# A change to a kernel

A Trainium2 kernel in Tile. Each change is traced through the code before it is run; then its result is given, and at the end why.

## The inputs

From the reference program:

~~~python
D_MODEL = 1024
BATCH = 1
SEQ = 512
DEPTH = 2
BLOCK_Q = 128
EPS = 1e-6
NEG_INF = -1e30
ROPE_THETA = 10000.0
MLA_HEADS = 8
MLA_Q_RANK = 256
MLA_KV_RANK = 128
MLA_NOPE = 64
MLA_ROPE = 32
MLA_QK = MLA_NOPE + MLA_ROPE
MLA_V = 64
SB_HEADS = 8
SB_DIM = 64
SB_WIDTH = SB_HEADS * SB_DIM
FOX_HEADS = 16
FOX_DIM = 64
FOX_WIDTH = FOX_HEADS * FOX_DIM
D_FF = ((8 * D_MODEL // 3 + 255) // 256) * 256
EVEN_IN = MLA_Q_RANK + MLA_KV_RANK + MLA_ROPE + 3 * SB_WIDTH
EVEN_OUT = MLA_HEADS * MLA_V + SB_WIDTH
ODD_IN = 3 * FOX_WIDTH + FOX_HEADS
ODD_OUT = FOX_WIDTH
DEPTH_2 = 1
N_MEM = 256
MLSTM_HEADS = 4
MLSTM_HEAD_DIM = D_MODEL // MLSTM_HEADS
MLSTM_DIM = MLSTM_HEADS * MLSTM_HEAD_DIM
MLSTM_CHUNK = 128
CONV_WIDTH = 4
SGU_GROUPS = 8
SGU_GROUP_DIM = D_MODEL // SGU_GROUPS
SGU_DIM = SGU_GROUPS * SGU_GROUP_DIM
SGU_CHUNK = 128
N_BRANCH = 2
IN_WIDTHS = (2 * MLSTM_DIM, MLSTM_DIM, MLSTM_DIM, MLSTM_HEADS, MLSTM_HEADS, SGU_DIM, SGU_DIM, N_BRANCH * D_MODEL)
def setup_inputs(seed=0):
    out = dict(first_inputs(seed))
    for name, value in second_inputs(seed + 1).items():
        if name != "x":
            out[name + "_2"] = value
    return out
def setup_inputs(seed=0):
    import zlib
    import numpy as np
    out = dict(_drawn_inputs(seed))
    spreads = {}
    factors = {'l0_mla_q_a_norm': 3.482,
     'l0_mla_q_norm': 2.677,
     'l0_mla_k_norm': 2.927,
     'norm_mix_g_2': 4.083,
     'b_gate_2': 8.0,
     'conv_b_2': 35.214,
     'mh_norm_g_2': 8.0,
     'sgu_norm_g_2': 5.923,
     'b_s_2': 5.2,
     'norm_x_g_2': 8.0,
     'norm_mem_g_2': 8.0,
     'norm_moe_g_2': 3.078,
     'b_rg_2': 29.988,
     'b_re_2': 19.912,
     'norm_f_g_2': 7.947}
    for name, (base, spread) in spreads.items():
        noise = np.random.default_rng([zlib.crc32(name.encode()), seed]).standard_normal(out[name].shape)
        drawn = base * np.exp(spread * noise) if base else spread * noise
        out[name] = __import__('jax').numpy.asarray(drawn.astype(out[name].dtype))
    for name, factor in factors.items():
        out[name] = (out[name] * factor).astype(out[name].dtype)
    return out
~~~

## The kernel

This version passes the check below. Parts that the changes do not touch are left out, as marked.

~~~python
from contextlib import ExitStack
import concourse.bass as bass
import concourse.tile as tile
from concourse import mybir
F32 = mybir.dt.float32
F32R = mybir.dt.float32r
BF = mybir.dt.bfloat16
I32 = mybir.dt.int32
U32 = mybir.dt.uint32
AF = mybir.ActivationFunctionType
ALU = mybir.AluOpType
AX = mybir.AxisListType
# ... lines 13 to 28 left out
class K:
    def __init__(self, ctx, tc, a, o):
# ... lines 31 to 34 left out
        self.rp = e(tc.tile_pool(name="rp", bufs=1))
        self.wstack = e(ExitStack())
        self.act = self.wstack.enter_context(tc.tile_pool(name="act", bufs=1))
        self.wp = self.wstack.enter_context(tc.tile_pool(name="wp", bufs=1))
        self.tstack = e(ExitStack())
        self.tmp = self.tstack.enter_context(tc.tile_pool(name="tmp", bufs=2))
        self.ps = e(tc.tile_pool(name="ps", bufs=4, space=PSUM))
        self.pt = e(tc.tile_pool(name="pt", bufs=2, space=PSUM))
# ... lines 43 to 58 left out
    def at(self):
        return self.pa.tile([128, 512], F32, name="at", tag="at")
    def mm(self):
        return self.ps.tile([128, 512], F32, name="mm", tag="mm")
    def tr(self):
        return self.pt.tile([128, 512], F32, name="tr", tag="tr")
    def wload(self, src, nk, C, raws=None):
        pieces = self.wpieces(src, nk, C, raws)
        p = next(pieces)
        for n in pieces:
            yield p
            p = n
        yield p
    def wraw(self, src, k0, nk, C, eng=None):
        n = min(max(1, 2048 // C), nk - k0)
        raw = self.rp.tile([128, 2048], F32, name="raw", tag="raw", bufs=2)
        (eng or self.nc.sync).dma_start(raw[:, : n * C].rearrange("p (k c) -> p k c", c=C), src[:, k0:k0 + n, :])
        return raw
    def wpieces(self, src, nk, C, raws=None):
# ... lines 78 to 80 left out
        for k0 in range(0, nk, kb):
            n = min(kb, nk - k0)
            raw = raws.pop(0) if raws else self.wraw(src, k0, nk, C)
            for s0 in range(0, n, max(1, kb // 2)):
                m = min(max(1, kb // 2), n - s0)
                hi = self.wp.tile([128, 1024], F32R, name="whi", tag="whi", bufs=4)
                lo = self.wp.tile([128, 1024], F32R, name="wlo", tag="wlo", bufs=4)
                rr = raw[:, s0 * C:(s0 + m) * C]
                nc.scalar.copy(hi[:, : m * C], rr)
                nc.vector.tensor_tensor(out=lo[:, : m * C], in0=rr, in1=hi[:, : m * C].bitcast(F32), op=ALU.subtract)
                h3 = hi[:, : m * C].rearrange("p (k c) -> p k c", c=C)
                l3 = lo[:, : m * C].rearrange("p (k c) -> p k c", c=C)
                for kk in range(m):
                    out.append((k0 + s0 + kk, h3[:, kk], l3[:, kk]))
                    if kk == m - 1:
                        yield out
# ... lines 97 to 99 left out
        mt(ps, ahi, bhi, start=start, stop=False)
        mt(ps, ahi, blo, start=False, stop=False)
        mt(ps, alo, bhi, start=False, stop=stop)
    def ws(self, *args, **kw):
        for _ in self.ws_steps(*args, **kw):
            pass
    def ws_steps(self, src, nk, C, hT, evac, N=512):
        nj = C // 128
        ps = [None] * nj
        for piece in self.wload(src, nk, C):
            for j in range(nj):
                if piece[0][0] == 0:
                    ps[j] = self.mm()
                for k, hi, lo in piece:
                    bh, bl = hT(k)
                    self.mm3(ps[j][:, :N], hi[:, j * 128:(j + 1) * 128], lo[:, j * 128:(j + 1) * 128], bh, bl, k == 0, k == nk - 1)
                if piece[-1][0] == nk - 1:
                    evac(j, ps[j])
                yield
    def narrow(self, src, hT, evac):
        nc = self.nc
        raw = self.rp.tile([128, 2048], F32, name="raw", tag="raw", bufs=2)[:, :256].rearrange("p (k c) -> p k c", c=32)
        both = self.wp.tile([128, 1024], F32R, name="whi", tag="whi", bufs=4)[:, :512].rearrange("p (k c) -> p k c", c=64)
        nc.sync.dma_start(raw, src)
        nc.scalar.copy(both[:, :, :32], raw)
        nc.vector.tensor_tensor(out=both[:, :, 32:], in0=raw, in1=both[:, :, :32].bitcast(F32), op=ALU.subtract)
        ps = self.mm()
        for k in range(8):
            for n in range(2):
                nc.tensor.matmul(ps[:64, :], both[:, k, :], hT(k)[n], start=k + n == 0, stop=k + n == 8)
        part = self.tmp.tile([128, D], F32, name="xn", tag="xn")[:64, :512]
        nc.scalar.copy(part, ps[:64, :])
        sel = self.tmp.tile([64, 36], F32, name="sel_n", tag="sel_n", bufs=1)
        nc.vector.tensor_reduce(out=sel[:, :32], in_=self.ident[:64, :64].rearrange("p (j f) -> p f j", f=32), op=ALU.add, axis=AX.X)
        nc.vector.tensor_copy(sel[:, 32:], sel[:, 4:8])
        ps = self.mm()
        nc.tensor.matmul(ps[:36, :], sel[:], part, start=True, stop=True)
        evac(0, ps)
    def ts(self, *args, **kw):
        for _ in self.ts_steps(*args, **kw):
            pass
    def ts_steps(self, src, nk, C, hT, evac, nt=4, first=False, last=False, whole=False, fine=False, bank=None, raws=None):
        ps = [None] * nt
        n = -(-nk // 2)
# ... lines 144 to 148 left out
        elif last and n > 2:
            sizes = [1] * (n - 3) + [3]
        pieces = self.wload(src, nk, C, raws)
        for size in sizes:
            group = [kk for _ in range(size) for kk in next(pieces)]
            for t in range(nt):
                if group[0][0] == 0:
                    ps[t] = (bank or self.mm)()
                for k, hi, lo in group:
                    ah, al = hT(k)
                    sl = slice(t * 128, (t + 1) * 128)
                    self.mm3(ps[t][:, :C], ah[:, sl], al[:, sl], hi, lo, k == 0, k == nk - 1)
                    if (whole or fine) and k % 2 and k != group[-1][0]:
                        yield
                if group[-1][0] == nk - 1:
                    evac(t, ps[t])
                yield
    def rstd(self, out, ss, n, act=False):
        nc = self.nc
        w = ss.shape[-1]
        P = ss.shape[0]
# ... lines 170 to 187 left out
    def bcast(self, src, n, name, pool=None, tag=None, eng=None, bufs=1):
        t = (pool or self.tmp).tile([128, n], F32, name=name, tag=tag or name, bufs=bufs)
        (eng or self.nc.gpsimd).dma_start(t[:], bass.AP(tensor=src.tensor, offset=src.offset, ap=[[0, 128], [1, n]]))
        return t
    def norm_tile(self, src, gb, n=D, act=True):
# ... lines 193 to 195 left out
        nc.scalar.activation(xn, src, AF.Square, accum_out=ss[:])
        rs = self.tmp.tile([128, 1], F32, name="rs", tag="rs", bufs=4)
        self.rstd(rs[:], ss[:], n, act)
        nc.vector.scalar_tensor_tensor(xn, src, rs[:], gb, op0=ALU.mult, op1=ALU.mult)
        return xn
    def split_out(self, ps, hi, lo):
        self.nc.scalar.copy(hi, ps)
        self.nc.vector.tensor_tensor(out=lo, in0=ps, in1=hi.bitcast(F32), op=ALU.subtract)
    def to_T(self, src, nk, hi, lo, t):
        nc = self.nc
        for k0 in range(0, nk, 4):
            m = min(4, nk - k0)
            pt = self.tr()
            for k in range(m):
                nc.tensor.transpose(pt[:, k * 128:(k + 1) * 128], src[:, (k0 + k) * 128:(k0 + k + 1) * 128], self.ident[:])
            p3 = pt[:, : m * 128].rearrange("p (k c) -> p k c", c=128)
            self.split_out(p3, hi[:, k0:k0 + m, t * 128:(t + 1) * 128], lo[:, k0:k0 + m, t * 128:(t + 1) * 128])
    def new_T(self, pool=None):
        hi = (pool or self.act).tile([128, 8, 512], F32R, name="hThi", tag="hThi")
        lo = (pool or self.act).tile([128, 8, 512], F32R, name="hTlo", tag="hTlo")
        return hi, lo
    def norm_T(self, gb, pinned=False, pool=None):
        hi, lo = self.new_T(pool)
        nc, xn = self.nc, {}
        if pinned:
            self.nc = Engines(nc, scalar=Pinned(self.nc.scalar, self.tc))
        with self.tc.high_priority(offset=500):
            for t in range(4):
                xn[t] = self.norm_tile(self.x[:, t, :], gb[:])
                if not pinned:
                    self.to_T(xn[t], 8, hi, lo, t)
                elif t > 0:
                    self.to_T(xn[t - 1], 8, hi, lo, t - 1)
            if pinned:
# ... lines 230 to 267 stand in the diff
                            sl = slice(t * 256, (t + 1) * 256)
                            for j in range(4):
                                js = slice(j * 128, (j + 1) * 128)
                                for k in range(8):
                                    bh, bl = hT(k)
                                    self.mm3(ps[j][:, sl], w0[k][0][:, js], w0[k][1][:, js], bh[:, sl], bl[:, sl], k == 0, k == 7)
                                if t == 1:
# ... lines 275 to 286 stand in the diff
                self.nc.vector.tensor_copy(out, src)
            else:
                self.nc.vector.tensor_scalar(out, src, scale, None, op0=ALU.mult)
        else:
            if scale is None:
                self.nc.scalar.copy(out, src)
            else:
                self.nc.scalar.mul(out, src, scale)
    def attn_steps(self, pool, pairs):
        nc = self.nc
        po = {}
        def logits(s):
            kp, q, k = pairs[s // 4][:3]
            i = s % 4
            n = (i + 1) * 128
            out = []
            for h in range(2):
                ps = self.at()
                nc.tensor.matmul(ps[:, :n], q(h)[:kp, i * 128:n], k(h)[:kp, :n], start=True, stop=False)
                nc.tensor.matmul(ps[:, i * 128:n], self.identb[:], self.mask_q[:], start=False, stop=True)
                nm = pool.tile([128, 1], F32, name="nm", tag="nm", bufs=4)
                nc.vector.tensor_reduce(out=nm[:], in_=ps[:, :n], op=ALU.max, axis=AX.X, negate=True)
                p = pool.tile([128, 512], F32, name="p", tag="p", bufs=3)
                l = pool.tile([128, 1], F32, name="l", tag="l", bufs=4)
                nc.scalar.activation(p[:, :n], ps[:, :n], AF.Exp, bias=nm[:], accum_out=l[:])
                nc.vector.reciprocal(l[:], l[:])
                nc.vector.tensor_scalar(p[:, :n], p[:, :n], l[:], None, op0=ALU.mult)
                out.append(p)
            return out
        def turn(s, ps):
            i = s % 4
            out = []
            for h, p in enumerate(ps):
                pt = self.tr()
# ... lines 321 to 324 left out
                self.copy(i + h, pT[:, :n], pt[:, :n])
                out.append(pT)
            return out
        def values(s, pTs):
            v, ohi, olo = pairs[s // 4][3:]
            i = s % 4
            if i == 0:
                po[s // 4] = self.mm()
            o = po[s // 4]
            for h, pT in enumerate(pTs):
                for b in range(i + 1):
                    nc.tensor.matmul(o[h * 64:(h + 1) * 64, i * 128:(i + 1) * 128], v(h, b), pT[:, b * 128:(b + 1) * 128], start=b == 0, stop=b == i)
            if i == 3:
                self.split_out(o[:], ohi, olo)
        n = 4 * len(pairs)
        p = logits(0)
        for s in range(n):
            yield s
            pn = logits(s + 1) if s + 1 < n else None
            yield s
            pT = turn(s, p)
            yield s
            values(s, pT)
            p = pn
    def sb_head(self, pool, q, k, v, po):
        nc = self.nc
        sps = {}
        for kb in (3, 2, 1, 0):
            n = 512 - kb * 128
            z = self.mm()
# ... lines 355 to 362 left out
            if kb < 3:
                nc.tensor.matmul(z[:, 128:256], self.nones[:], sps[kb + 1][:, :128], start=False, stop=False, skip_group_check=True)
            if kb < 2:
                late = sps[3][:, 128:256] if kb else sps[3][:, 256:]
                nc.tensor.matmul(z[:, 256:n], self.nones[:], late, start=False, stop=False, skip_group_check=True)
# ... lines 368 to 372 left out
            if n == 128:
                nc.tensor.matmul(z[:, :n], self.ntri[:], sp[:, :n], start=False, stop=True, skip_group_check=True)
            else:
# ... lines 376 to 378 left out
                nc.vector.tensor_tensor(out=spl[:, :n], in0=sp[:, :n], in1=sph[:, :n].bitcast(F32), op=ALU.subtract)
                nc.tensor.matmul(z[:, :n], self.ntri_r[:], sph[:, :n], start=False, stop=False, skip_group_check=True)
                nc.tensor.matmul(z[:, :n], self.ntri_r[:], spl[:, :n], start=False, stop=True, skip_group_check=True)
# ... lines 382 to 384 left out
            yield
        for kb in range(4):
            nc.tensor.matmul(po[:, kb * 128:], v(kb), sps[kb, "a"][:, :512 - kb * 128], start=kb == 0, stop=kb == 3)
    def sincos(self, pool, pos, keep, act):
# ... lines 389 to 392 left out
        for i, f in enumerate(INV_FREQ):
# ... lines 394 to 413 left out
    def rope(self, pool, x, t, H):
# ... lines 415 to 419 left out
        m = [pool.tile([128, H, 16], F32, name=f"rp{i}", tag=f"rp{i}", bufs=2) for i in range(4)]
# ... lines 421 to 424 left out
        g.tensor_tensor(out=r1, in0=m[0][:], in1=m[1][:], op=ALU.subtract)
        g.tensor_tensor(out=r2, in0=m[2][:], in1=m[3][:], op=ALU.add)
    def heads_T(self, src, H, w, dst, t, scale=None):
        nc = self.nc
        for h0 in range(0, H, 4):
            pt = self.tr()
            m = min(4, H - h0)
            for h in range(m):
                nc.tensor.transpose(pt[:w, h * 128:(h + 1) * 128], src[:, h0 + h, :], self.ident[:])
            self.copy(t, dst[:w, h0:h0 + m, t * 128:(t + 1) * 128], pt[:w, : m * 128].rearrange("p (h c) -> p h c", c=128), scale)
# ... lines 435 to 437 left out
    def even_(self):
        nc, a, tc = self.nc, self.a, self.tc
        ex = tc.tile_pool
# ... lines 441 to 446 left out
        for t in range(4):
# ... lines 448 to 450 left out
            if t in (1, 2):
                raws.append(self.wraw(a["w_a"], 4 * len(raws), 8, 416, sync))
# ... lines 453 to 466 left out
        with ex(name="e_act", bufs=1) as ea:
# ... lines 468 to 473 left out
            with ex(name="e_pre", bufs=1) as ep:
# ... lines 475 to 486 left out
                def ev_a(t, ps):
                    pj = ep.tile([128, 416], F32, name="pj", tag="pj", bufs=2)
                    nc.scalar.copy(pj[:], ps[:, :416])
# ... lines 490 to 495 left out
                self.ts(a["w_a"], 8, 416, hT, ev_a, first=True, raws=raws)
# ... lines 497 to 502 left out
                self.ws(a["w_sbk"], 8, 512, hT, lambda j, ps: self.copy(j, sk[:, j, :], ps[:]))
                turns = []
                for g in range(2):
                    def ev_uq(t, ps):
# ... lines 507 to 511 left out
                        nc.scalar.copy(x[:], p3)
# ... lines 513 to 517 left out
                        turns.append(lambda g=g: self.heads_T(x, 4, 96, mq[:, 4 * g:4 * g + 4], t, 96 ** -0.5))
                    uq = self.ts_steps(a["w_uq"][g], 2, 384, lambda k: (cqh[:, k], cql[:, k]), ev_uq, bank=self.at)
                    def ev_kv(t, ps):
# ... lines 521 to 525 left out
                        nc.scalar.copy(x[:, :, :64], p3)
# ... lines 527 to 533 left out
                        turns.append(lambda g=g: self.heads_T(x, 4, 96, mk[:, 4 * g:4 * g + 4], t))
                    ukv = self.ts_steps(a["w_ukv"][g], 1, 512, lambda k: (ckh[:, k], ckl[:, k]), ev_kv, bank=self.at)
                    if g == 0:
                        fill = self.ws_steps(a["w_sbq"], 8, 512, hT, ev_sq)
                    else:
                        fill = self.ts_steps(a["w_sbv"], 8, 512, hT, lambda t, ps: self.copy(t, sv[:, t, :], ps[:]))
                    for steps in (uq, ukv):
                        for _ in steps:
# ... lines 542 to 553 left out
            with ex(name="e_at", bufs=1) as ep:
                self.mark("e.attn")
                def pair(pr, o=(None, None)):
                    return (96, lambda h: mq[:, 2 * pr + h, :], lambda h: mk[:, 2 * pr + h, :],
                            lambda h, b: mv[:, b, (2 * pr + h) * 64:(2 * pr + h + 1) * 64], *o)
# ... lines 559 to 585 left out
    def odd(self):
# ... lines 587 to 589 left out
        with tc.tile_pool(name="o_act", bufs=1) as oa:
# ... lines 591 to 610 left out
            with tc.tile_pool(name="o_f", bufs=1) as of:
# ... lines 612 to 635 left out
            with tc.tile_pool(name="o_at", bufs=1) as ep:
                qk = {}
                def proj(b):
                    for n in "qk":
                        qk[n, b] = ep.tile([128, 4, 512], F32, name="f" + n, tag="f" + n, bufs=2)
                    def ev(t, ps):
# ... lines 642 to 648 left out
                        hs = slice(b * 4, b * 4 + 4)
                        nc.gpsimd.tensor_copy(x[:, 0:4, 64:65], dec[:, t, hs][:, :, None])
                        nc.gpsimd.tensor_copy(x[:, 4:8, 65:66], ndec[:, t, hs][:, :, None])
                        for i, (n, gg) in enumerate((("q", gq), ("k", gk))):
# ... lines 653 to 656 left out
                            src = pt[:66, :].rearrange("p (h c) -> p h c", c=128)
# ... lines 658 to 662 left out
                def pair(p):
                    b, o = p // 2, p % 4
                    oh, ol = (oh1, ol1) if p < 4 else (oh2, ol2)
                    return (66, lambda h: qk["q", b][:, 2 * (p % 2) + h, :], lambda h: qk["k", b][:, 2 * (p % 2) + h, :],
                            lambda h, kb: v[:, kb, (2 * p + h) * 64:(2 * p + h + 1) * 64], oh[:, o], ol[:, o])
# ... lines 668 to 682 left out
    def mixer(self):
# ... lines 684 to 689 left out
        with tc.tile_pool(name="m_act", bufs=1) as ma:
# ... lines 691 to 694 left out
            C = ma.tile([128, 4, 2, 257], F32, name="C", tag="C")
# ... lines 696 to 710 left out
            with tc.tile_pool(name="m_if", bufs=1) as mi:
# ... lines 712 to 733 left out
                def ev_if(j, ps):
# ... lines 735 to 743 left out
                    for c in range(4):
                        sl = slice(c * 128, (c + 1) * 128)
# ... lines 746 to 748 left out
                    for c in range(4):
                        sl = slice(c * 128, (c + 1) * 128)
# ... lines 751 to 939 left out
    def cross(self, n1, n2, n3):
        nc, a, tc = self.nc, self.a, self.tc
        tt = nc.vector.tensor_tensor
        with tc.tile_pool(name="x_act", bufs=1) as xa:
# ... lines 944 to 1003 left out
    def piece(self):
# ... lines 1005 to 1013 left out
        t = pool.tile([128, 2048], F32, name="raw", tag=tag, bufs=n)[:].rearrange("p (a b) -> p a b", a=2)
        p, r = self.order[self.next_piece - 1]
        src = self.a["e_w13"][p, r] if r < 8 else self.a["e_w2"][p, r - 8] if p < 15 else self.a["e_w2_last"][r - 8]
        self.nc.sync.dma_start(t.rearrange("p a b -> p (a b)"), src.rearrange("p a b -> p (a b)") if r < 8 else src.rearrange("p f h c -> p (f h c)"))
        self.pieces.append(t)
    def expert_regs(self, j):
        sl = lambda b: self.regs[0:1, b:b + 16][:, bass.ds(j, 1)]
        sp = [mybir.EngineType.SP]
        return (self.nc.values_load(sl(1), engines=sp, min_val=0, max_val=15),
                self.nc.values_load(sl(17), engines=sp, min_val=0, max_val=1))
# ... lines 1024 to 1032 left out
    def ring(self, n, name, pool=None, **kw):
        self.rings.append((n, pool or self.ctx.enter_context(self.tc.tile_pool(name=name, bufs=1, **kw)), name if pool else "ring"))
        for i in range(n):
            self.piece()
    def moe(self, out):
# ... lines 1038 to 1041 left out
        ts = nc.vector.tensor_scalar
# ... lines 1043 to 1058 left out
        slot = ma.tile([128, 4, E], F32, name="slot")
# ... lines 1060 to 1066 left out
        def gather(sel, early=()):
# ... lines 1068 to 1079 left out
            for k0 in range(0, 8, 2):
# ... lines 1081 to 1086 left out
                xe.append(xp.tile([128, 2, 256], F32, name="xe", tag="xe", bufs=4))
# ... lines 1088 to 1095 left out
        with tc.tile_pool(name="moe_r", bufs=1, side="right") as mr:
# ... lines 1097 to 1101 left out
            pair, part = T_([128, 36], "pair"), T_([128, 128], "part")
# ... lines 1103 to 1143 left out
            hs = {}
# ... lines 1145 to 1160 left out
            def first_max(v, r, m, q, j):
                shape = [128, r.stop - r.start, *q.shape[2:]]
                m, q, j = m[:, r], q[:, r], j[:, r]
                last = lambda x: x[:, :, :, None].to_broadcast(shape) if len(shape) == 4 else x.to_broadcast(shape)
# ... lines 1165 to 1218 left out
            xp = e(tc.tile_pool(name="moe_x", bufs=1, reuse_waits="tile"))
# ... lines 1220 to 1230 left out
            ex, pg, e2, dn = (jx, *(x[:, :, 0] for x in (gm, jg, v1)))
# ... lines 1232 to 1252 left out
        mp = e(tc.tile_pool(name="moe_w", bufs=1, side="right", reuse_waits="tile"))
# ... lines 1254 to 1257 left out
        def hidden(pg, pu, gs, r, n=1):
            sg = mp.tile([128, 512], F32, name="sg", tag="sgm", bufs=1)
            nc.scalar.activation(sg[:], pg[:], AF.Silu, scale=r)
            for c in range(n):
                sl = slice(c * 512 // n, (c + 1) * 512 // n)
                stt(sg[:, sl], sg[:, sl], gs, pu[:, sl], op0=ALU.mult, op1=ALU.mult)
            return sg
        def turn(sg, n=1):
            hT = mp.tile([128, 4, 128], F32, name="hT", tag="hT", bufs=1)
            flat = hT[:].rearrange("p f s -> p (f s)")
            for c in range(n):
                pt = self.mm()
                sl = slice(c * 512 // n, (c + 1) * 512 // n)
# ... lines 1271 to 1296 left out
        def quarters(y):
            sl, yh, yl = y
            return [(slice(sl.start + c, sl.start + c + 256), yh[:, c:c + 256], yl[:, c:c + 256]) for c in (0, 256)]
        def combine(sT, ys, wide=False):
            for sl, yh, yl in ys:
                for t in range(4):
# ... lines 1303 to 1307 left out
                    xs = self.x[:, t, sl]
                    tt(out=xs, in0=xs, in1=o, op=ALU.add)
                    yield t, sl
        def block_rows(j):
# ... lines 1312 to 1329 left out
            for i in range(2):
                xs = mp.tile([128, 512], F32, name="xs_j", tag=("yh", "yl")[i], bufs=1)
                ps = self.at()
                sl = slice(i * 512, (i + 1) * 512)
# ... lines 1334 to 1341 left out
                xe.append(xp.tile([128, 4, 128], F32, name="xe_j", tag="xe", bufs=4))
                tt(out=xe[i][:], in0=pt[:].rearrange("p (k s) -> p k s", s=128), in1=gc[:, k4, None].to_broadcast([128, 4, 128]), op=ALU.mult)
            return (xe,) + scatter(lambda t: sel[:, t, :], lambda t: gj[:, t, :], 2)
        def block(rows, weights):
            xe, sT, gs = rows
            pg, pu = self.mm(), self.mm()
# ... lines 1348 to 1352 left out
            sg = hidden(pg, pu, gs[:, 0:1], gs[:, 1:2])
            hT = turn(sg)
            ys = []
            for i in range(2):
                py = self.mm()
                w = weights(4 + i)[:].rearrange("p a (b c) -> p (a b) c", c=512)
                for f in range(4):
                    pe.matmul(py[:], hT[:, f, :], w[:, f], start=f == 0, stop=f == 3)
                ys.append(split_y(i, py))
            return sT, ys
        def split():
# ... lines 1364 to 1368 left out
            ts(few[:, 0], to2[:, :, 0], 32.0, 32.0, op0=ALU.is_le, op1=ALU.mult)
            stt(few[:, 0], to2[:, :, 1], 64.0, few[:, 0], op0=ALU.is_gt, op1=ALU.mult)
            nc.vector.memset(few[:, 0, :2], 0.0)
            ts(c2[:, :, 0], few[:, 0], -1.0, 64.0, op0=ALU.mult, op1=ALU.add)
            ts(c2[:, :, 1], few[:, 0], 64.0, None, op0=ALU.add)
            ts(regs[:, 33:49], few[:, 0], 1 / 32, None, op0=ALU.mult)
            ts(few[:, 1], rowi[:].to_broadcast([128, h]), 32.0, 1 / 32, op0=ALU.is_lt, op1=ALU.mult)
# ... lines 1376 to 1383 left out
            ts(w2, s2, 1.0, 64.0, op0=ALU.is_ge, op1=ALU.mult)
            ts(w[:, :, h:], s2, 64.0, -128.0, op0=ALU.is_gt, op1=ALU.mult)
            tt(out=s2, in0=s2, in1=w2, op=ALU.add)
            tt(out=s2, in0=s2, in1=w[:, :, h:], op=ALU.add)
        def further():
# ... lines 1389 to 1392 left out
            tt(out=cum, in0=tot[:], in1=cap[:], op=ALU.subtract)
            ts(nb, cum, 0.0, None, op0=ALU.is_gt)
# ... lines 1395 to 1400 left out
            ts(ej, ej, float(E - 1), 1.0, op0=ALU.min, op1=ALU.add)
            nc.vector.tensor_copy(obj[:, :, 0], ej)
            tt(out=nb, in0=cum, in1=nb, op=ALU.subtract)
# ... lines 1404 to 1407 left out
            tt(out=bj, in0=io[:, :16], in1=bj, op=ALU.subtract)
            stt(cj, bj, 128.0, cj, op0=ALU.mult, op1=ALU.add)
            ts(obj[:, :, 1], cj, -128.0, None, op0=ALU.add)
            nc.vector.tensor_copy(regs[:, 0:1], cum[:, E - 1:E])
            ts(regs[:, 1:17], ej, -1.0, None, op0=ALU.add)
            ts(regs[:, 17:33], regs[:, 1:17], 1, None, op0=ALU.bitwise_and)
            ts(regs[:, 1:17], regs[:, 1:17], 1, None, op0=ALU.logical_shift_right)
        def take():
            w = self.pieces.pop(0)
            return w
        def quad(Q):
            sel = ma.tile([128, 4, 2, 128], F32R, name="sel", tag="sel", bufs=1)
            for t in range(4):
                for p in range(2):
                    c0 = 4 * Q + 2 * p
                    ts(sel[:, t, p], io[:], slot[:, t, c0:c0 + 1], None, op0=ALU.is_equal)
                    stt(sel[:, t, p], io[:], slot[:, t, c0 + 1:c0 + 2], sel[:, t, p].bitcast(F32), op0=ALU.is_equal, op1=ALU.add)
            return sel, gather(lambda t: sel[:, t].rearrange("p a s -> p (a s)"))
        def pair(P, sel):
            sT, gs = scatter(lambda t: sel[:, t, P % 2], lambda t: gparts[:, t, P, :], 3)
            if P < 2:
                nc.vector.tensor_copy(gs[T:, 0:1], gs[T:, 1:2])
            else:
                ts(gs[:, 1:2], gs[:, 1:2], gs[:, 0:1], second[:, P:P + 1], op0=ALU.subtract, op1=ALU.mult)
                tt(out=gs[:, 0:1], in0=gs[:, 0:1], in1=gs[:, 1:2], op=ALU.add)
            return sT, gs
        def parts(P):
            if P < 2:
                return [(0, T, slice(0, 1)), (T, T, slice(1, 2))]
            x = nc.values_load(regs[0:1, 33 + P:34 + P], engines=[mybir.EngineType.PE], min_val=0, max_val=1)
            return [(0, 32, bass.ds(x, 1)), (32, 32, slice(0, 1)), (64, 32, slice(1, 2)), (96, 32, slice(1, 2))]
        last = iter(())
        def over():
            ws = [self.place() for _ in range(2)]
            n_over = nc.values_load(regs[0:1, 0:1], min_val=0, max_val=15)
            with tc.For_i(0, n_over, 1) as j:
# ... lines 1444 to 1448 left out
                for _ in self.finish(combine(sT, quarters(ys[0]) + quarters(ys[1])), 0):
                    pass
        for P in range(16):
            Q, pr = P // 2, P % 2
            if P == 15:
                norm = self.final(out, pe, fc, ones)
                next(norm)
            self.mark(f"moe{Q}.{pr}")
            runs = parts(P)
            pg, pu = self.mm(), self.mm()
            for k in range(8):
                if k == 1 or pr and k == 5:
                    for _ in range(4):
                        next(last, None)
                if not pr and k == (3 if P else 1):
                    for _ in range(3):
                        next(steps, None)
                w = take()
                for o, c in ((pg, 0), (pu, 512)):
# ... lines 1468 to 1470 left out
                if P == 15 and k in (1, 2):
                    next(norm)
                if P == 0 and k == 6:
                    cols = pair(0, sel)
            sT, gs = cols
            sg = hidden(pg, pu, gs[:, 0:1], gs[:, 2:3], 1 + P // 15)
            if pr and Q < 7:
                xe = next(steps)
            if not pr:
                for _ in last:
                    pass
            hT = turn(sg, 1 + P // 15)
            if not pr:
                cols = pair(P + 1, sel)
            if P == 15:
                self.table("natural_log_exp_and_others")
            if pr and Q < 7:
                next(steps)
                cols = pair(P + 1, sel)
# ... lines 1490 to 1494 left out
            for q in range(4):
                if P < 15:
                    if q % 2 == 0:
                        py = self.mm()
# ... lines 1499 to 1503 left out
                    if q % 2:
                        ys.append(split_y(q // 2, py))
                else:
                    py = self.mm()
# ... lines 1508 to 1512 left out
                    self.split_out(py[:, :256], *y)
                    for _ in done:
                        pass
                    done = self.finish(combine(sT, [(slice(q * 256, q * 256 + 256), *y)], True), q)
            for _ in done:
                pass
            last = combine(sT, ys[::-1], True) if P < 15 else iter(())
# ... lines 1520 to 1523 left out
    def place(self):
        n, pool, tag = self.rings[0]
        return pool.tile([128, 2, D], F32, name="ring", tag=tag, bufs=n)
    def final(self, out, pe, gain, ones):
        nc, mp = self.nc, self.mp
        self.o_ss = mp.tile([128, 4, 4], F32, name="fss")
        self.tmp = mp
# ... lines 1531 to 1534 left out
        gb = self.place()
# ... lines 1536 to 1538 left out
        yield
        for i in range(2):
            ps, sl = self.at(), slice(i * 512, (i + 1) * 512)
            pe.matmul(ps[:], ones[:], diag[:, sl], start=True, stop=True)
            self.copy(i, self.o_gb[:, sl], ps[:])
            yield
    def finish(self, steps, i):
        nc, ss = self.nc, self.o_ss
        tt = nc.vector.tensor_tensor
        for n, (t, sl) in enumerate(steps):
            i += n in (4, 8, 12)
            xs, scr = self.x[:, t, sl], self.o_scr[:, t * 256:(t + 1) * 256]
            if i == 3 and t > 1:
                nc.vector.scalar_tensor_tensor(scr, xs, 1.0, xs, op0=ALU.mult, op1=ALU.mult, accum_out=ss[:, i, t:t + 1])
            else:
                nc.scalar.activation(scr, xs, AF.Square, accum_out=ss[:, i, t:t + 1])
            if i < 3:
                nc.gpsimd.tensor_tensor(out=self.o_rows[t][:, sl], in0=xs, in1=self.o_gb[:, sl], op=ALU.mult)
# ... lines 1557 to 1560 left out
            if i == 3 and t % 2:
                r = slice(t - 1, t + 1)
# ... lines 1563 to 1575 left out
            yield
    def out_proj(self, w, hi, lo, done=(0, 0), between=None):
        self.mark("out_proj")
        for half in range(2):
            if half and between:
                between()
            for _ in self.out_steps(w, hi, lo, half, done[half], 8 - done[half], last=half == 1):
                pass
    def out_steps(self, w, hi, lo, half, k0, n, **kw):
        def ev(t, ps):
            xs = self.x[:, t, half * 512:(half + 1) * 512]
            self.nc.vector.tensor_tensor(out=xs, in0=xs, in1=ps[:], op=ALU.add)
        return self.ts_steps(w[half][:, k0:k0 + n], n, 512, lambda k: (hi[k0 + k], lo[k0 + k]), ev, **kw)
TWO_PI = 6.283185307179586
PI_LO = 3.1415925
ROUND = 12582912.0
CW = [6.28125, 0.0019350051879882812, 3.0199159819e-07]
INV_FREQ = [1.0, 0.5623413324356079, 0.3162277638912201, 0.17782793939113617, 0.10000000149011612, 0.05623413249850273,
            0.03162277489900589, 0.017782794311642647, 0.009999999776482582, 0.005623413249850273, 0.003162277629598975,
            0.0017782794311642647, 0.0010000000474974513, 0.000562341301701963, 0.0003162277571391314, 0.00017782794020604342]
def pack(i):
    import numpy as np
    w = {}
    def blk(m, c):
        k, f = m.shape
        return np.ascontiguousarray(m.reshape(k // 128, 128, f // c, c).transpose(2, 1, 0, 3))
    win = i["l0_w_in"]
    w["w_a"] = blk(win[:, :416], 416)[0]
    w["w_sbq"] = blk(win[:, 416:928], 512)[0]
    w["w_sbk"] = blk(win[:, 928:1440], 512)[0]
    w["w_sbv"] = blk(win[:, 1440:], 512)[0]
    w["w_uq"] = blk(i["l0_mla_w_q_up"], 384)
    u = i["l0_mla_w_kv_up"].reshape(128, 2, 4, 2, 64).transpose(0, 1, 3, 2, 4).reshape(128, 1024)
    w["w_ukv"] = blk(u, 512)
    for l in ("l0", "l1"):
# ... lines 1611 to 1617 stand in the diff
    w["m_w_qk"] = blk(win[:, :2048], 512)
    w["m_w_v"] = blk(win[:, 2048:3072], 512)
    w["m_w_o"] = blk(win[:, 3072:4096], 512)
    w["m_w_if"] = blk(np.pad(win[:, 4096:4104], ((0, 0), (0, 24))), 32)[0]
    w["m_w_u"] = blk(win[:, 4104:5128], 512)
    w["m_w_sv"] = blk(win[:, 5128:6152], 512)
    w["m_w_g"] = blk(win[:, 6152:], 512)
    w["m_w_out"] = blk(i["w_out_2"][0], 512)
    w["m_conv_w"] = np.ascontiguousarray(i["conv_w_2"][0].reshape(4, 16, 128).transpose(2, 1, 0))
    w["m_conv_b"] = np.ascontiguousarray(i["conv_b_2"][0].reshape(16, 128).T)
    w["m_w_sT"] = np.ascontiguousarray(i["w_s_2"][0].transpose(2, 0, 1))
    w["m_b_sT"] = np.ascontiguousarray(i["b_s_2"][0].T)
    w["m_b_if"] = np.ascontiguousarray(i["b_if_2"])
    w["m_b_gate"] = np.ascontiguousarray(i["b_gate_2"])
    w["m_norm_mix"] = np.ascontiguousarray(i["norm_mix_g_2"])
    w["m_mh_norm"] = np.ascontiguousarray(i["mh_norm_g_2"])
    w["m_sgu_norm"] = np.ascontiguousarray(i["sgu_norm_g_2"])
    w["x_w_q"] = blk(i["w_xq_2"][0], 512)
    w["x_w_k"] = blk(i["w_xkv_2"][0][:, :1024], 512)
    w["x_w_v"] = blk(i["w_xkv_2"][0][:, 1024:], 512)
    w["x_w_o"] = blk(i["w_xo_2"][0], 512)
    w["x_mem"] = np.ascontiguousarray(i["mem_2"])
    w["x_norm_x"] = np.ascontiguousarray(i["norm_x_g_2"])
    w["x_norm_mem"] = np.ascontiguousarray(i["norm_mem_g_2"])
    w["e_norm_c"] = np.ascontiguousarray(i["norm_moe_g_2"].reshape(8, 128).T)
    w["norm_f_c"] = np.ascontiguousarray(i["norm_f_g_2"].reshape(8, 128).T)
    w["e_b"] = np.concatenate([i["b_rg_2"][0], i["b_re_2"][0]])
    w["e_w_r"] = blk(np.concatenate([i["w_rg_2"][0], i["w_re_2"][0]], 1), 36)[0]
    w13 = np.stack([i["w1_2"][0], i["w3_2"][0]], 2).reshape(16, 2, 8, 128, 1024)
    w["e_w13"] = np.ascontiguousarray(w13.transpose(0, 2, 3, 1, 4))
    w2 = i["w2_2"][0].reshape(16, 2, 2, 2, 128, 2, 512)
    w["e_w2"] = np.ascontiguousarray(w2.transpose(0, 5, 2, 4, 3, 1, 6)).reshape(16, 4, 128, 2, 2, 512)
    w["e_w2_last"] = np.ascontiguousarray(i["w2_2"][0][30:].reshape(2, 4, 128, 4, 256).transpose(3, 2, 1, 0, 4))
    win = i["l1_w_in"]
    w["w_fqk"] = blk(np.stack([win[:, :1024].reshape(1024, 4, 256), win[:, 1024:2048].reshape(1024, 4, 256)], 2).reshape(1024, 2048), 512)
    w["w_fv"] = blk(win[:, 2048:3072], 512)
    w["w_f"] = blk(np.pad(win[:, 3072:], ((0, 0), (0, 16))), 32)[0]
    for n in ("l1_fox_f_bias", "l1_fox_q_norm", "l1_fox_k_norm", "x", "positions", "l0_attn_norm", "l0_mla_q_a_norm", "l0_mla_kv_a_norm", "l0_mla_q_norm", "l0_mla_k_norm", "l0_ffn_norm", "l1_attn_norm", "l1_ffn_norm"):
        w[n] = np.ascontiguousarray(i[n])
    return w
def build(ctx, tc, a, out):
    k = K(ctx, tc, a, out)
    k.even()
    k.ffn(a["l0_ffn_norm"], a["l0_w_gu"], a["l0_w_dn"], own=True)
# ... lines 1662 to 1666 left out
def kernel(**inputs):
    import numpy as np
    import concourse.bacc as bacc
    from concourse.bass_utils import run_bass_kernel_spmd
    arrays = pack({n: np.asarray(v) for n, v in inputs.items()})
# ... lines 1672 to 1678 left out
~~~

## The check

Each version is built for the chip and then run in the instruction-level simulator with its race detector on. The run must end, and the outputs must be finite and agree with the reference within bounds. A version can fail by a data race, a semaphore race, a deadlock, NaN or inf, wrong values, a read of memory that it has not written, or a refusal by the build. The simulator fills memory that was never written with NaN and refuses most reads of bytes that still belong to an earlier tile. Tile gives a tile its slot at its first write; tiles of one tag take their slots in the order in which the code first writes them, while other ready work may be reordered; a deadlock over slots is found when the kernel is built. The race detector takes semaphore waits and drains, with what follows from them, as order. Queue order serves between TensorE's matmuls and transposes, except in the row-tile case below; on another engine it does not order a compute instruction's write after an earlier compute instruction's read, whatever the distance. It also counts as data races, when nothing orders them, two engines on one PSUM bank and 32-partition quadrant, reads included; two matmuls from different row tiles of one tiling mode into one bank and quadrant; and two Pool instructions in which different Q7 cores both read or both write the same 16 partitions, the cores being counted from each operand's start partition. A wait on an engine's compute instruction covers its earlier compute instructions. Most reads of SBUF or PSUM bytes last written under another tensor's name are refused, padding included.

## Change 1, to the kernel above

~~~diff
--- before.py
+++ after.py
@@ -230,38 +230,93 @@
                 self.to_T(xn[3], 8, hi, lo, 3)
         self.nc = nc
         return lambda k: (hi[:, k], lo[:, k])
+    SEVEN = ((2, (0,), 0, True, False, 0, 0, 1),
+             (4, (0, 1), 1, True, False, 1, 2, 1),
+             (5, (0, 1, 3), 0, False, False, 1, 0, -1),
+             (6, (3,), 1, False, True, 1, 0, 1),
+             (3, (1, 3), 0, False, False, 1, 2, -1),
+             (0, (2,), 2, True, True, 0, 0, 1),
+             (1, (0, 1, 2, 3), 0, False, True, 0, 2, 1))
+    def forms_of(self, src, b0, b1, ring):
+        nc = self.nc
+        def load(blocks, p0, m):
+            w = ring.pop(0)
+            ring.append(w)
+            w = w[:, : m * 512].rearrange("p (k c) -> p k c", c=512)
+            for i, b in enumerate(blocks):
+                s = src[b][:, p0:p0 + m]
+                if i:
+                    nc.gpsimd.dma_start(w, s, accum_op=ALU.add)
+                else:
+                    nc.sync.dma_start(w, s)
+            return w
+        todo = [(f[1], p0, min(2, b1 - p0)) for f in self.SEVEN for p0 in range(b0, b1, 2)]
+        ahead = [load(*todo.pop(0)) for _ in range(len(ring) - 1)]
+        yield
+        while ahead:
+            if todo:
+                ahead.append(load(*todo.pop(0)))
+            yield ahead.pop(0)
+    def seven(self, forms, weights):
+        nc = self.nc
+        n = len(forms)
+        chains = [[bank(), bank()] for bank in (self.mm, self.at, self.tr)]
+        for form, _, c, start, stop, half, tokens, sign in self.SEVEN:
+            ps = chains[c]
+            for p0 in range(0, n, 2):
+                m = min(2, n - p0)
+                src = next(weights)
+                hi = self.wp.tile([128, 1024], F32R, name="whi", tag="whi", bufs=4)
+                lo = self.wp.tile([128, 1024], F32R, name="wlo", tag="wlo", bufs=4)
+                h3, l3 = (w[:, : m * 512].rearrange("p (k c) -> p k c", c=512) for w in (hi, lo))
+                nc.scalar.copy(h3, src)
+                nc.vector.tensor_tensor(out=l3, in0=src, in1=h3.bitcast(F32), op=ALU.subtract)
+                for t in range(2):
+                    sl = slice(t * 128, (t + 1) * 128)
+                    for k in range(m):
+                        ah, al = (f[:, form, sl] for f in forms[p0 + k])
+                        for i, (x, y) in enumerate(((ah, h3), (ah, l3), (al, h3))):
+                            nc.tensor.matmul(ps[t][:], x, y[:, k], start=start and p0 + k + i == 0, stop=stop and p0 + k == n - 1 and i == 2, skip_group_check=True)
+                    if p0 + m == n:
+                        xs = self.x[:, tokens + t, half * 512:(half + 1) * 512]
+                        nc.vector.tensor_tensor(out=xs, in0=xs, in1=ps[t][:], op=ALU.add if sign > 0 else ALU.subtract)
     def ffn(self, g, wgu, wdn, own=False):
         nc = self.nc
         gb = self.bcast(g, D, "gb")
         with self.tc.tile_pool(name="ff", bufs=1) as fp:
             def pair():
-                return (fp.tile([128, 512], F32R, name="fhi", tag="fhi", bufs=13),
-                        fp.tile([128, 512], F32R, name="flo", tag="flo", bufs=13))
+                return [fp.tile([128, 7, 256], F32R, name=n, tag=n, bufs=4) for n in ("fhi", "flo")]
             w0 = []
-            for k0 in (0, 4):
-                raw = self.rp.tile([128, 2048], F32, name="raw", tag="raw", bufs=2)
-                nc.sync.dma_start(raw[:].rearrange("p (k c) -> p k c", c=512), wgu[0][:, k0:k0 + 4, :])
-                for k in range(4):
-                    hi, lo = pair()
-                    self.split_out(raw[:, k * 512:(k + 1) * 512], hi[:], lo[:])
-                    w0.append((hi, lo))
+            for k in range(8):
+                if k % 4 == 0:
+                    raw = self.rp.tile([128, 2048], F32, name="raw", tag="raw", bufs=2)
+                    nc.sync.dma_start(raw[:].rearrange("p (k c) -> p k c", c=512), wgu[0][:, k:k + 4, :])
+                if k % 3 == 0:
+                    both = [w[:].rearrange("p f c -> p (f c)") for w in pair()]
+                w0.append([w[:, k % 3 * 512:k % 3 * 512 + 512] for w in both])
+                self.split_out(raw[:, k % 4 * 512:k % 4 * 512 + 512], *w0[-1])
             hT = self.norm_T(gb, pool=fp if own else None)
-            for (b0, b1) in ((0, 6), (6, 11)):
-                hs = []
+            ring = []
+            for (b0, b1) in ((0, 4), (4, 8), (8, 11)):
+                forms = []
+                weights = self.forms_of(wdn, b0, b1, ring)
                 for b in range(b0, b1):
-                    pg = {}
+                    q = fp.tile([128, 7, 256], F32, name="q", tag="q", bufs=1)
                     def evac(j, ps):
+                        o = q[:, 2:4] if j % 2 == 0 else q[:, 0:2]
+                        o = o.rearrange("p f c -> p (f c)")
                         if j < 2:
-                            sg = fp.tile([128, 512], F32, name="sg", tag="sg", bufs=3)
-                            nc.scalar.activation(sg[:], ps[:], AF.Silu)
-                            pg[j] = sg
+                            nc.scalar.activation(o, ps[:], AF.Silu)
                             return
-                        sg = pg[j - 2]
+                        nc.vector.tensor_tensor(out=o, in0=o, in1=ps[:], op=ALU.mult)
+                        if j == 2:
+                            return
                         hi, lo = pair()
-                        nc.vector.tensor_tensor(out=sg[:], in0=sg[:], in1=ps[:], op=ALU.mult)
-                        nc.scalar.copy(hi[:], sg[:])
-                        nc.vector.tensor_tensor(out=lo[:], in0=sg[:], in1=hi[:].bitcast(F32), op=ALU.subtract)
-                        hs.append((hi, lo))
+                        for o, x, y, op in ((4, 3, 1, ALU.subtract), (5, 4, 2, ALU.subtract), (3, 2, 3, ALU.subtract), (6, 0, 5, ALU.add)):
+                            nc.vector.tensor_tensor(out=q[:, o], in0=q[:, x], in1=q[:, y], op=op)
+                        for o in (slice(0, 3), slice(3, 7)):
+                            self.split_out(q[:, o], hi[:, o], lo[:, o])
+                        forms.append((hi, lo))
                     if b == 0:
                         ps = [self.mm() for _ in range(4)]
                         for t in range(2):
@@ -275,12 +330,12 @@
                                     evac(j, ps[j])
                     else:
                         self.ws(wgu[b], 8, 512, hT, evac)
-                nk = 2 * (b1 - b0)
-                for half in range(2):
-                    def evac2(t, ps):
-                        xs = self.x[:, t, half * 512:(half + 1) * 512]
-                        nc.vector.tensor_tensor(out=xs, in0=xs, in1=ps[:], op=ALU.add)
-                    self.ts(wdn[half][:, 2 * b0:2 * b1, :], nk, 512, lambda k: (hs[k][0][:], hs[k][1][:]), evac2, last=b0 > 0 and half == 1)
+                    if b == b0:
+                        if b == 0:
+                            tiles = [(self.act if own else fp).tile([128, 8, 512], F32, name="ring" + n, tag=n) for n in ("hThi", "hTlo")]
+                            ring += [t[:, i:i + 2].rearrange("p k c -> p (k c)") for t in tiles for i in range(0, 8, 2)]
+                        next(weights)
+                self.seven(forms, weights)
     def copy(self, i, out, src, scale=None):
         if i % 2:
             if scale is None:
@@ -1611,7 +1666,7 @@
         g, u = i[l + "_w_gate"], i[l + "_w_up"]
         gu = np.stack([g.reshape(1024, 11, 256), u.reshape(1024, 11, 256)], 2).reshape(1024, 11 * 512)
         w[l + "_w_gu"] = blk(gu, 512)
-        w[l + "_w_dn"] = blk(i[l + "_w_down"], 512)
+        w[l + "_w_dn"] = np.ascontiguousarray(i[l + "_w_down"].reshape(11, 2, 128, 2, 512).transpose(1, 3, 2, 0, 4)).reshape(4, 128, 11, 512)
         o = i[l + "_w_o"] if l == "l1" else i[l + "_w_o"].reshape(2, 4, 128, 1024).transpose(1, 0, 2, 3).reshape(1024, 1024)
         w[l + "_w_o"] = blk(o, 512)
     win = i["w_in_2"][0]
~~~

### Trace

1. The diff, hunk by hunk.
 - `SEVEN`: table of (form, weight blocks, chain, start, stop, output half, token base, sign).
 - `forms_of`: a generator that loads weight blocks into `ring` slices with `nc.sync.dma_start`, and adds further blocks with `nc.gpsimd.dma_start(w, s, accum_op=ALU.add)`.
 - `seven`: six PSUM banks (two `mm`, two `at`, two `tr`), `whi`/`wlo` tiles, and updates of `self.x`.
 - `ffn`: `fhi`/`flo` become [128, 7, 256] with bufs=4, `w0` is packed three to a pair, and new `q` (bufs=1) replaces `sg`. Blocks run in passes (0,4), (4,8), (8,11).
 - The tail: `ring` is cut from two tiles of tags `hThi`/`hTlo`, then `next(weights)` and `self.seven`.
 - `pack`: `_w_dn` becomes [4, 128, 11, 512].

2. Which weight block is which? `reshape(11, 2, 128, 2, 512).transpose(1, 3, 2, 0, 4)` gives (k half, column half, partition, b, c). So src[0]=B11, src[1]=B12, src[2]=B21, src[3]=B22, each [128, 11, 512]. `src[b][:, p0:p0+m]` is [128, m, 512], matching `w`. No shape disagrees.

3. Which activation is in which slot? `ws` gives j=0,1 for gate halves and j=2,3 for up halves. Even j goes to `q[:, 2:4]`, so slot 2 = A11 (tokens 0–255) and slot 3 = A21. Odd j goes to `q[:, 0:2]`, so slot 0 = A12 and slot 1 = A22. At j=3 the loop computes q4=A21−A22=D, q5=D−A11, then q3=A11−A21 in place after q4 used the old q3, and q6=A12+D−A11. All seven slots are written before `split_out` reads 0:3 and 3:7.

4. Does the algebra give the product? Chain 0 after the first row is A11·B11, which goes to C11.
 - Chain 0 after row 3 adds (D−A11)(B11+B12+B22) and is subtracted from C12. Chain 1 after row 4 is D(B11+B12)+(A12+D−A11)B22 and is added to C12. The sum is A11·B12+A12·B22, correct.
 - C22 receives chain 1 after row 2, D(B11+B12), minus chain 0 after row 5, which has (A11−A21)(B12+B22) added. The result is A21·B12+A22·B22, correct.
 - C11 also gets A12·B21 from chain 2, correct.
 - C21 gets chain 0 after row 7: A21·B11−A22(B11+B12+B22)+A22(B11+B12+B21+B22) = A21·B11+A22·B21, correct.
 Signs, halves and token bases 0 and 2 agree with `self.x[:, tokens + t, ...]`. Sums of up to four fp32 blocks add little rounding.

5. Do the accumulation flags hold? `start=start and p0 + k + i == 0` is true once per chain and bank, on rows 1, 2 and 6. Rows 3, 4, 5 and 7 have start=False, so the matmul adds where the written bit is set. The Trainium skill's PSUM page says the bits change only by TensorE, clear per bank and quadrant, and permits a synchronised read in mid group. Each `ps[t]` has its own bank, so no other group's start clears it. VectorE reads `ps[t]` before the next row's matmuls write it; Tile tracks both on one tile and makes the matmul wait. `skip_group_check=True` is passed on every matmul. Closed.

6. Can the bank slots deadlock? `seven` holds two of four `mm`, both `tr` and two `at`. The `pa` count is in left-out lines; `ps` and `pt` take six of eight banks, and `logits` holds two `at` tiles per call. The next `ws` needs four `mm`, first written after the chains in code order, and the chains are released by their last VectorE read, which needs no later tile. No cycle.

7. Does the generator count match? At `forms_of(...)` nothing runs; the body begins at `next(weights)`, after `ring` holds 2×4 = 8 slices of 1024. Pass (0,4): 7×2 = 14 loads, seven ahead into slices 0–6, then yield. The first `next` in `seven` loads slice 7 and yields slice 0. The second loads slice 0 again, by when the copy and subtract that read slice 0 are traced, so Tile waits on them. The last seven calls only drain. `seven` calls 7×2 = 14 times. Pass (8,11): p0=8 with m=2, then 10 with m=1; `seven` has p0=0 with m=2, then 2 with m=1. Equal, and with m=1 only the 512 written columns are read.

8. Are the accumulating DMAs legal and ordered? Accumulate is tied to GpSimd, and both ends are fp32, so no cast. The Trainium skill's DMA page warns that an accumulate beside another access of the same bytes loses writes and needs the earlier DMA's semaphore. For (0,1,2,3), one sync write and three Pool accumulates name the same `w`. Each is a write to the same tile bytes, so Tile records write-after-write between each pair and read-after-write to the ScalarE copy. Tile's clocks cover software and hardware DMA as separate processors and generate every wait. Closed by that tracking.

9. Do `fhi`/`flo` slots suffice? `w0` takes pairs at k=0, 3, 6, offsets up to 1536 of 1792. The form pair of b=0 takes slot 4; b=1 to 3 reuse the three `w0` slots, whose last readers are the b=0 matmuls. b=4 waits for the first form's release by the traced `seven`. Pass maximum is four. `q` is freed by `split_out` before the next block's j=0, and `evac` is called within its own iteration.

10. Ring placement. With `own`, `hT` lives in `fp` and the ring in `act` under `hThi`, after the even layer's tile; the odd layer's later tile waits for the ring's release. Without `own`, `hT` is in `act` and the ring in `fp`. Either way no live `hT` shares the ring's slot. Ring bytes are read only where DMA wrote them under the ring's name.

11. Space. Before, with `own`: 2×13×2048 + 3×2048 + 32768 = 92160 bytes. After: 2×4×7168 + 7168 + 32768 = 97280, a growth of 5120. Without `own`, `fp` rises from 59392 to the same 97280. Known others: raw 16384, `whi`/`wlo` 32768, `act` 32768, x 16384, `xn` and `gb` 12288, about 203 KiB with `fp`. Constants are in left-out lines, so the total cannot be formed; against about 208 KiB it is tight but shows no overflow.

12. Weighing. The printed lines give a correct seven-product scheme with matching counts and ordered accesses. The riskiest new access is the chain of Pool accumulates into a ring slice, closed by Tile's write-after-write waits. The remaining doubt is space in the second `ffn`. The forecast is a pass.

Verdict before the run: it passes the check (chance of passing: 75 in 100).

### Result

The version passed the check. It also gave the right result on a Trainium2 chip.

## Why change 1 passed

A near version deadlocked:

~~~text
DeadlockException: Deadlock detected!
Tile sel_n_11241 (needed by I-11242, InstTensorReduce from kernel.py::133) is waiting for a slot of tag 'sel_n' (without tag= or offset=, a tile's tag is its name) of pool 'tmp' (bufs=1); all of that tag's slots are held by sel_n_5787.
Tile ringhThi_3149 (needed by I-3368, InstDMACopy from kernel.py::251) is waiting for a slot of tag 'hThi' of pool 'act' (bufs=1); all of that tag's slots are held by ringhThi_3148.
Tile ringhTlo_3153 (needed by I-3376, InstDMACopy from kernel.py::251) is waiting for a slot of tag 'hTlo' of pool 'act' (bufs=1); all of that tag's slots are held by ringhTlo_3152.
[cut]
~~~

From that version to this one:

~~~diff
--- before.py
+++ after.py
@@ -297,6 +297,5 @@
                 self.split_out(raw[:, k % 4 * 512:k % 4 * 512 + 512], *w0[-1])
             hT = self.norm_T(gb, pool=fp if own else None)
-            ring = [(self.act if own else fp).tile([128, 8, 512], F32, name="ring" + n, tag=n)[:, i:i + 2].rearrange("p k c -> p (k c)")
-                    for n in ("hThi", "hTlo") for i in range(0, 8, 2)]
+            ring = []
             for (b0, b1) in ((0, 4), (4, 8), (8, 11)):
                 forms = []
@@ -333,4 +332,7 @@
                         self.ws(wgu[b], 8, 512, hT, evac)
                     if b == b0:
+                        if b == 0:
+                            tiles = [(self.act if own else fp).tile([128, 8, 512], F32, name="ring" + n, tag=n) for n in ("hThi", "hTlo")]
+                            ring += [t[:, i:i + 2].rearrange("p k c -> p (k c)") for t in tiles for i in range(0, 8, 2)]
                         next(weights)
                 self.seven(forms, weights)
~~~

The place where this could most easily have broken is the birth of the ring. Its eight slices must lie in two tiles, one per tag, because in `forms_of` the list rotates with `w = ring.pop(0)` and `ring.append(w)`, and tags `hThi` and `hTlo` of pool `act` have a single slot each.

The passing version makes `tiles` once, one `.tile` call per name, and cuts each with `t[:, i:i + 2]` in steps of two: 2 × 4 = 8 slices of 1024 values.

The near version called `.tile(...)` inside the comprehension over both `n` and `i`, so it made eight tiles, four per tag. The message shows this: `ringhThi_3149` waits for a slot held by `ringhThi_3148`, and `ringhTlo_3153` for one held by `ringhTlo_3152`, both at a DMA copy. The first tile of a tag is still to be used again on later turns of the ring, so its release lies behind loads that need the second tile. The waiting `sel_n_11241` is likely a consequence further down.

The rule comes from the code (`bufs=1`, one tag) and from the message. The move under `if b == 0` also differs between the versions; no run separates it.

The trace in hindsight. The forecast was right. Steps 7 and 10 decided it: the ring of 2×4 = 8 slices with matching calls, and no live `hT` in the ring's slot. Neither said that one tile per tag is what keeps the ring alive, which is the near version's fault.

Step 11 stands on a recount. Without `own` the old `fp` held 2×13×2048 + 3×2048 = 59392, correct, and the new holds 57344 + 7168 + 32768 = 97280, also correct; the list, with `act` 32768 in full, sums to 16384+32768+32768+16384+12288+97280 = 207872 bytes, which is 203 KiB as stated.

Step 6 rested on the left-out `pa` count, step 11 on left-out constants; the result settles both doubts.

To carry over. When a ring of buffers is cut from tiles of a tag with one slot, check that the `.tile` call runs once per tag and only the slicing repeats.
